# A change to a kernel

A Trainium2 kernel in Tile for eight cores. Each change is traced through the code before it is run; then its result is given, and at the end why.

## The inputs

From the reference program:

~~~python
D_MODEL = 2048
BATCH = 1
SEQ = 512
DEPTH = 1
HEAD_DIM = 64
A_HEADS = 8
A_WIDTH = A_HEADS * HEAD_DIM
DILATED_PAIRS = ((128, 1), (512, 4), (2048, 16))
B_WIDTH = 512
CONV_WIDTH = 31
C_Q_HEADS = 16
C_KV_HEADS = 2
C_WIDTH = C_Q_HEADS * HEAD_DIM
C_WINDOW = 128
MIX_WIDTH = A_WIDTH + B_WIDTH + C_WIDTH
IN_WIDTHS = (A_WIDTH, A_WIDTH, A_WIDTH,
             B_WIDTH, B_WIDTH,
             C_WIDTH, C_KV_HEADS * HEAD_DIM, C_KV_HEADS * HEAD_DIM)
IN_WIDTH = sum(IN_WIDTHS)
D_FF = -(-(8 * D_MODEL) // (3 * 256)) * 256
BLOCK = 128
EPS = 1e-6
kernel_name = "hybrid_dilated_conformer_swa_sink_block"
_drawn_inputs = setup_float32
def setup_float32(seed: int = 0) -> dict:
    key = jax.random.key(0)
    ks = jax.random.split(key, 17)
    f32 = jnp.float32
    nrm = lambda k, shp: jax.random.normal(k, shp, dtype=f32)
    return {
        "x": nrm(ks[0], (BATCH, SEQ, D_MODEL)),
        "norm1_g": 1.0 + 0.02 * nrm(ks[1], (DEPTH, D_MODEL)),
        "w_in": nrm(ks[2], (DEPTH, D_MODEL, IN_WIDTH)) * D_MODEL ** -0.5,
        "a_q_g": 1.0 + 0.02 * nrm(ks[3], (DEPTH, HEAD_DIM)),
        "a_k_g": 1.0 + 0.02 * nrm(ks[4], (DEPTH, HEAD_DIM)),
        "conv_w": nrm(ks[5], (DEPTH, CONV_WIDTH, B_WIDTH)) * CONV_WIDTH ** -0.5,
        "conv_b": 0.02 * nrm(ks[6], (DEPTH, B_WIDTH)),
        "conv_ln_g": 1.0 + 0.02 * nrm(ks[7], (DEPTH, B_WIDTH)),
        "conv_ln_b": 0.02 * nrm(ks[8], (DEPTH, B_WIDTH)),
        "c_q_g": 1.0 + 0.02 * nrm(ks[9], (DEPTH, HEAD_DIM)),
        "c_k_g": 1.0 + 0.02 * nrm(ks[10], (DEPTH, HEAD_DIM)),
        "c_sinks": 0.5 * nrm(ks[11], (DEPTH, C_Q_HEADS)),
        "w_out": nrm(ks[12], (DEPTH, MIX_WIDTH, D_MODEL)) * MIX_WIDTH ** -0.5,
        "norm2_g": 1.0 + 0.02 * nrm(ks[13], (DEPTH, D_MODEL)),
        "w_gate": nrm(ks[14], (DEPTH, D_MODEL, D_FF)) * D_MODEL ** -0.5,
        "w_up": nrm(ks[15], (DEPTH, D_MODEL, D_FF)) * D_MODEL ** -0.5,
        "w_down": nrm(ks[16], (DEPTH, D_FF, D_MODEL)) * D_FF ** -0.5,
    }
def setup_float32(seed=0):
    import zlib
    import numpy as np
    out = dict(_drawn_inputs(seed))
    spreads = {}
    factors = {'norm1_g': 6.191,
     'a_q_g': 8.0,
     'a_k_g': 8.0,
     'conv_b': 17.287,
     'conv_ln_g': 35.366,
     'conv_ln_b': 36.42,
     'c_q_g': 8.0,
     'c_k_g': 8.0,
     'c_sinks': 200.0,
     'norm2_g': 12.438}
    for name, (base, spread) in spreads.items():
        noise = np.random.default_rng([zlib.crc32(name.encode()), seed]).standard_normal(out[name].shape)
        drawn = base * np.exp(spread * noise) if base else spread * noise
        out[name] = __import__('jax').numpy.asarray(drawn.astype(out[name].dtype))
    for name, factor in factors.items():
        out[name] = (out[name] * factor).astype(out[name].dtype)
    return out
def setup_inputs():
    return {k: jnp.asarray(v).astype(jnp.bfloat16) for k, v in setup_float32(0).items()}
~~~

## The kernel

This version passes the check below. Parts that the changes do not touch are left out, as marked.

~~~python
import contextlib
import numpy as np
import ml_dtypes
import concourse.bass as bass
from concourse import mybir
BF = mybir.dt.bfloat16
F32 = mybir.dt.float32
FR = mybir.dt.float32r
A = mybir.AluOpType
AF = mybir.ActivationFunctionType
AX = mybir.AxisListType
EPS = 1e-6
NEG = -1e30
GROUP = [list(range(8))]
# ... lines 15 to 20 stand in the diff
        "conv_ln_b": (None, ALL),
        "c_sinks": (None, ALL),
        "w_out": (None, None, ALL),
        "norm2_g": (None, ALL),
# ... lines 25 to 31 left out
    ident = (i == j).astype(np.float32)
    ident2 = (i % 64 == np.arange(64)[None, :]).astype(np.float32)
    blk = (i // 64 == j // 64).astype(np.float32) / 64.0
# ... lines 35 to 45 left out
    t2 = np.concatenate(mC + hi + lo, 1)
    return t1.astype(ml_dtypes.bfloat16), t2.astype(ml_dtypes.bfloat16)
def kernel(tc, ins, outs):
    nc = tc.nc
    V, S, G, T = nc.vector, nc.scalar, nc.gpsimd, nc.tensor
# ... lines 51 to 53 left out
    t2d = nc.inline_tensor(t2np, name="tab2")
    dep_info = mybir.DependencyInfo(mybir.DependencyClass.Sync, mybir.DependencyReason.DATA)
    def after(a, b):
        tc.add_manual_dep(a.ins, b.ins.name, dep_info)
# ... lines 58 to 64 stand in the diff
            return pp.tile([128, 512], F32, name="bank", tag="bank")
        def bankb():
            return pp.tile([128, 1024], BF, name="bankb", tag="bank")
        t1 = cp.tile([128, 320], BF, name="t1")
        ident, ident2, blk = t1[:, 0:128], t1[:, 128:192], t1[:, 192:320]
        identr = cp.tile([128, 128], FR, name="identr")
        ones = cp.tile([128, 128], BF, name="ones")
        onesr = cp.tile([128, 128], FR, name="onesr")
        onesm = cp.tile([8, 64], F32, name="onesm")
        g1 = cp.tile([128, 16], F32, name="g1")
        vec = cp.tile([128, 8], F32, name="vec")
        ckg = cp.tile([128, 64], BF, name="ckg")
        sink = cp.tile([128, 2], BF, name="sink")
        qs = cp.tile([128, 2], F32, name="qs")
        skf = cp.tile([128, 2], F32, name="skf")
# ... lines 80 to 86 stand in the diff
        gC = [mp.tile([128, 8, 256], BF, name=f"gC{h}") for h in range(2)]
        x1 = mp.tile([128, 2, 512], BF, name="x1")
        x1g = [mp.tile([128, 2, 256], BF, name=f"x1g{h}") for h in range(2)]
        gX = [mp.tile([128, 8, 512], BF, name=f"gX{h}") for h in range(2)]
        st1 = [mp.tile([1, 512], F32, name="st1")] * 2
        gst1 = [mp.tile([8, 512], F32, name=f"gst1{h}") for h in range(2)]
        st2 = [mp.tile([1, 256], FR, name=f"st2{h}") for h in range(2)]
        gst2 = [mp.tile([8, 256], FR, name=f"gst2{h}") for h in range(2)]
        RB = [mp.tile([128, 256], F32, name=f"RB{h}") for h in range(2)]
        gA = [[mp.tile([128, 8, 256], BF, name=f"gA0{i}") for i in range(5)], []]
        gL = [mp.tile([128, 4, 256], BF, name="gL0"), None]
        cur = [None, 0]
        def bcast(dst, src, pattern="R p f -> S p R f", sizes=None):
# ... lines 100 to 106 stand in the diff
            S.activation(t, t, AF.Ln, bias=1.0)
            S.activation(t, t, AF.Exp, scale=-1.0)
        def sigmoid(dst, src, tmp):
            V.tensor_scalar(tmp, src, -43.0, None, A.max)
            sigmoid2(tmp)
        def fill(g, n):
            r = None
            for _ in range(n):
                r = next(g, None)
            return r
# ... lines 117 to 122 left out
        def gate_up(hf):
# ... lines 124 to 151 left out
            for i in range(6):
                pg = bank()
                n = 0
                for t in range(2 if i < 5 else 1):
                    c0 = t * 768 + i * 128 if i < 5 else 640
                    for k in range(16):
                        mm = T.matmul(pg[:, t * 256:(t + 1) * 256], wgu[:, k, c0:c0 + 128], gx[:, k, :], start=k == 0, stop=k == 15)
                        n += 1
                        if n % 2 == 0:
                            next(fin, None)
                        yield mm
                drain(fin)
# ... lines 164 to 384 stand in the diff
                    for e in range(2):
                        hs = slice(e * 64, e * 64 + 64)
                        V.scalar_tensor_tensor(qC[:, e, c], psC[hs, c], qs[hs, 1:2], r[hs, :], A.mult, A.mult)
                def qkA_norm(h, ps, r):
# ... lines 389 to 415 stand in the diff
                    ysq = wa.tile([64, 256], BF, name="ysq", bufs=1)
                    yo = wa.tile([64, 256], F32, name="yo", tag="t64")
                    S.activation(yo[:], yp[64:128, 0:256], AF.Identity, bias=vec[0:64, 4:5])
                    V.tensor_tensor(y[:], yp[0:64, 0:256], yo[:], A.add)
                    V.tensor_tensor(ysq[:], y[:], y[:], A.mult)
                    ys[h] = y, ysq
                def conv_send(h):
                    sp = bank()
                    for j, t in enumerate(ys[h]):
                        T.matmul(sp[0:1, j * 256:(j + 1) * 256], ones[0:64, 0:1], t[:], start=True, stop=True)
                    S.copy(st1[h][:], sp[0:1, :])
                    bcast(gst1[h][:], st1[h][:], "R p f -> S (R p) f")
                ln = {}
                def ln_a(h):
# ... lines 430 to 436 stand in the diff
                    S.activation(e2[hi, :], mu[0:64, 0:256], AF.Square)
                    V.tensor_tensor(e2[hi, :], mu[hi, 0:256], e2[hi, :], A.subtract)
                    V.tensor_scalar(e2[hi, :], e2[hi, :], 0.0, EPS, A.max, A.add)
                    S.activation(e2[hi, :], e2[hi, :], AF.Ln)
# ... lines 441 to 446 left out
                def ln_send(h):
                    bcast(gAB[h][64:128, :, :], mixAB[h][64:128, :])
                class Unit:
# ... lines 450 to 454 left out
                    def scores(self):
                        qb, nk, k0 = self.qb, self.nk, self.k0
                        self.sp = sp = bank()
                        if self.dil:
                            T.matmul(sp[:, 0:nk], identr[:], mskA[:, 512 - nk:512], start=True, stop=False)
                            T.matmul(sp[:, 0:nk], qA[:, qb * 128:(qb + 1) * 128], kA[:, 0:nk], start=False, stop=True)
                            return
# ... lines 462 to 468 stand in the diff
                        spv = self.sp[:, 0:H * nk].rearrange("p (h c) -> p h c", h=H)
                        negM = wa.tile([128, H], F32, name="negM" + tag)
                        V.tensor_reduce(negM[:], spv, AX.X, A.max, negate=True)
                        if not self.dil:
# ... lines 473 to 481 left out
                    def diag(self):
                        H, den = self.H, self.den
                        if not self.dil:
                            V.tensor_tensor(den[:], den[:], self.es[:], A.add)
                        V.reciprocal(den[:], den[:])
                        self.dg = wa.tile([128, H, 128], BF, name="dg" + "CA"[self.dil])
                        for h in range(H):
                            V.tensor_scalar(self.dg[:, h, :], ident, den[:, h:h + 1], None, A.mult)
                    def turn(self):
# ... lines 491 to 496 left out
                        self.pT = wa.tile([128, 512], BF, name="pT" + "CA"[self.dil], tag="pT", bufs=3)
                        n = nkb * H * 128
                        if self.dil:
                            V.tensor_copy(self.pT[:, 0:n], tp[:, 0:n])
                        else:
                            S.copy(self.pT[:, 0:n], tp[:, 0:n])
# ... lines 503 to 511 stand in the diff
                        V.tensor_copy(mixC[hf][h * 64:h * 64 + 64, :].rearrange("p (b c) -> p b c", b=2), opv[:, h])
                    bcast(gC[hf][:], mixC[hf][:])
                def outA(hf, op):
                    V.tensor_copy(mixAB[hf][0:64, :], op[0:64, 0:256])
                    bcast(gAB[hf][0:64, :, :], mixAB[hf][0:64, :])
                po = {}
                def o_windowed(hf):
# ... lines 519 to 526 stand in the diff
                            yield T.matmul(pm, wo[:, 1, k, m * 128:(m + 1) * 128], gC[hf][:, k, :], start=False, stop=False, skip_group_check=True)
                def o_rest(hf):
                    for m in range(2):
                        pm = po[hf][:, m * 256:(m + 1) * 256]
# ... lines 531 to 536 left out
                    sq1 = wp.tile([128, 512], BF, name="sq1", bufs=1)
# ... lines 538 to 540 left out
                def x1_stat(hf, sq1):
                    sps = bank()
                    for m in range(2):
                        T.matmul(sps[0:1, 0:256], ones[:, 0:1], sq1[:, m * 256:(m + 1) * 256], start=m == 0, stop=m == 1)
                    V.tensor_copy(st2[hf][:], sps[0:1, 0:256])
                    bcast(gst2[hf][:], st2[hf][:], "R p f -> S (R p) f")
                def rb_tile(hf):
                    rs2 = bank()
                    T.matmul(rs2[:, 0:256], onesr[0:8, :], gst2[hf][:], start=True, stop=True)
                    rt = wp.tile([128, 256], F32, name="rt", tag="sg")
# ... lines 551 to 683 stand in the diff
                paced(drain(oc1))
                paced(fill(gl, 12))
                drain(o_rest(1))
                with urgent():
                    sq1 = x1_send(1)
# ... lines 689 to 698 stand in the diff
            gO = [lp.tile([128, 8, 256], BF, name=f"gO{i}") for i in range(4)]
            wd = lp.tile([128, 8, 5, 256], BF, name="wd")
            wdl = lp.tile([128, 4, 256], BF, name="wdl")
# ... lines 702 to 707 left out
            coll2 = tc.collective(
                replica_groups=GROUP,
                shared_outs=[t[:] for t in gA[1] + [gL[1]] + gO],
                sems=11,
            )
            with coll2 as cc, tc.manual_schedule(engines={mybir.EngineType.PE, mybir.EngineType.DVE, mybir.EngineType.Activation}):
                cur[:] = [cc, 0]
                drain(gate_up(1))
# ... lines 716 to 733 left out
~~~

## The check

Each version is built for the chip and then run in the instruction-level simulator with its race detector on. The run must end, and the outputs must be finite and agree with the reference within bounds. A version can fail by a data race, a semaphore race, a deadlock, NaN or inf, wrong values, a read of memory that it has not written, or a refusal by the build. The simulator fills memory that was never written with NaN and refuses most reads of bytes that still belong to an earlier tile. Tile gives a tile its slot at its first write; tiles of one tag take their slots in the order in which the code first writes them, while other ready work may be reordered; a deadlock over slots is found when the kernel is built.

## Change 1, to the kernel above

~~~diff
--- before.py
+++ after.py
@@ -15,6 +15,7 @@
 ALL = ("core_a", "core_b", "hbm")
 def input_shard_spec():
     return {
+        "x": (None, ALL, None),
         "conv_w": (None, None, ALL),
         "conv_b": (None, ALL),
         "conv_ln_g": (None, ALL),
@@ -58,7 +59,7 @@
     cst = tc.sbuf_pool(name="cst", bufs=1)
     main = tc.sbuf_pool(name="main", bufs=1)
     wk = tc.sbuf_pool(name="wk", bufs=2)
-    stack = contextlib.ExitStack()
+    stack, stack0 = contextlib.ExitStack(), contextlib.ExitStack()
     psp = tc.psum_pool(name="psp", bufs=8)
     with cst as cp, main as mp, wk as wp, psp as pp:
         def bank():
@@ -80,7 +81,6 @@
         nsk = cp.tile([128, 2], F32, name="nsk")
         wo = mp.tile([128, 2, 8, 256], BF, name="wo")
         wgu = mp.tile([128, 16, 1408], BF, name="wgu")
-        xs = mp.tile([128, 4, 256], BF, name="xs")
         mixAB = [mp.tile([128, 256], BF, name=f"mixAB{h}") for h in range(2)]
         mixC = [mp.tile([128, 256], BF, name=f"mixC{h}") for h in range(2)]
         gAB = [mp.tile([128, 8, 256], BF, name=f"gAB{h}") for h in range(2)]
@@ -100,7 +100,10 @@
             cc = cur[0]
             s = cc.sems[cur[1]]
             cur[1] += 1
-            inc = cc.remote_dma_broadcast_einops(dst, src, remote_sem=s, repeat=pattern, sizes=sizes)
+            if pattern == "p s c":
+                inc = cc.remote_dma_broadcast_einops(dst, src, remote_sem=s, rearrange="R p S c -> S p R c")
+            else:
+                inc = cc.remote_dma_broadcast_einops(dst, src, remote_sem=s, repeat=pattern, sizes=sizes)
             cc.wait_inc(s, inc, acquire=[dst])
         def sigmoid2(t):
             S.activation(t, t, AF.Exp, scale=-1.0)
@@ -164,221 +167,208 @@
                 fin = finish(i, pg)
             drain(fin)
             yield
+        early = stack0.enter_context(tc.sbuf_pool(name="early", bufs=1))
+        ep = early
+        xs = ep.tile([64, 8, 256], BF, name="xs")
+        hT = [ep.tile([128, 8, 4, 64], BF, name=f"hT{c}") for c in range(4)]
+        kall = ep.tile([64, 8, 128], FR, name="kall")
+        vall = ep.tile([128, 8, 64], BF, name="vall")
         coll = tc.collective(
             replica_groups=GROUP,
-            shared_outs=[t[:] for t in gAB + gC + gst1 + gX + gst2 + gA[0] + [gL[0]]],
-            sems=18,
+            shared_outs=[t[:] for t in hT + [xs, kall, vall] + gAB + gC + gst1 + gX + gst2 + gA[0] + [gL[0]]],
+            sems=25,
         )
-        with tc.sbuf_pool(name="early", bufs=1) as ep, coll as cc:
+        with coll as cc:
             cur[:] = [cc, 0]
-            hT = ep.tile([128, 16, 512], BF, name="hT")
             w = ep.tile([128, 16, 576], BF, name="w")
-            t2 = ep.tile([128, 1280], BF, name="t2")
-            mskC, mskH, mskL = t2[:, 0:256], t2[:, 256:768], t2[:, 768:1280]
+            mskC = ep.tile([128, 256], BF, name="mskC")
             mskA = ep.tile([128, 512], FR, name="mskA")
-            g1s = ep.tile([16, 128], BF, name="g1s")
-            stg = ep.tile([32, 128], BF, name="stg")
-            cw = ep.tile([32, 64], BF, name="cw")
             w2 = ep.tile([128, 16], F32, name="w2")
             Wd = ep.tile([128, 16, 64], BF, name="Wd")
             hp = ep.tile([128, 544], BF, name="hp")
-            ss = ep.tile([128, 4], F32, name="ss")
-            ssp = ep.tile([128, 4], F32, name="ssp")
-            msx = ep.tile([128, 4], F32, name="msx")
-            e2x = ep.tile([128, 4], F32, name="e2x")
-            rs = ep.tile([128, 4], F32, name="rs")
-            kss = ep.tile([128, 4], F32, name="kss")
-            dgE = ep.tile([128, 4, 128], BF, name="dgE")
+            ss = ep.tile([128, 2], F32, name="ss")
+            RS = ep.tile([128, 64], F32, name="RS")
+            id2f = ep.tile([128, 64], F32, name="id2f")
+            epsT = ep.tile([128, 1], F32, name="epsT")
             qA = ep.tile([64, 512], FR, name="qA")
             kA = ep.tile([64, 512], FR, name="kA")
             qC = ep.tile([64, 2, 512], FR, name="qC")
-            kC = ep.tile([64, 512], FR, name="kC")
-            vAC = ep.tile([128, 4, 128], BF, name="vAC")
-            vA, vC = vAC[:, :, 0:64], vAC[:, :, 64:128]
-            ckn = ep.tile([128, 4, 64], FR, name="ckn")
-            xh = wgu[:].rearrange("p k c -> p (k c)")[:, 0:8192].rearrange("p (r c) -> p r c", r=4)
-            def x(rb, c0, c1):
-                return xh[:, rb, c0:c1]
+            vA = ep.tile([128, 4, 64], BF, name="vA")
+            wflat = wgu[:].rearrange("p k c -> p (k c)")
+            xo = wflat[:, 0:1024]
+            x2 = wflat[0:64, 1024:3072].rearrange("p (s c) -> p s c", s=8)
+            junk = wflat[:, 3072:4096]
+            hO = [wflat[:, 4096 + c * 256:4352 + c * 256] for c in range(4)]
+            mskH, mskL = wflat[:, 5120:5632], wflat[:, 5632:6144]
+            g1s, stg, cw = wflat[0:16, 6144:6272], wflat[0:32, 6272:6400], wflat[0:32, 6400:6464]
+            xv = ins["x"][0]
+            for h in range(2):
+                nc.sync.dma_start(out=xo[h * 64:h * 64 + 64, :].rearrange("p (c f) -> p c f", c=4),
+                                  in_=xv.rearrange("r (c h f) -> h r c f", h=2, f=256)[h])
             S.dma_start(out=t1[:], in_=t1d[:, :])
-            S.dma_start(out=g1s[:], in_=ins["norm1_g"][0].rearrange("(k p) -> k p", p=128))
-            G.memset(stg[:], 0.0)
-            G.memset(cw[:], 0.0)
+            S.dma_start(out=g1s, in_=ins["norm1_g"][0].rearrange("(k p) -> k p", p=128))
+            G.memset(stg, 0.0)
+            G.memset(cw, 0.0)
             V.memset(ones[:], 1.0)
             V.tensor_copy(onesr[:], ones[:])
             V.memset(onesm[:], 1.0 / 512)
+            V.memset(epsT[:], EPS)
             V.memset(hp[:], 0.0)
             pid = nc.sync.partition_id()
             kv = nc.sync.snap(pid // 4)
-            xv = ins["x"][0]
-            xr = xv.rearrange("(r p) c -> p r c", p=128)
+            pidT = nc.tensor.partition_id()
+            kvT = nc.tensor.snap(pidT // 4)
+            quT = nc.tensor.snap(pidT % 4)
             wi = ins["w_in"][0].rearrange("(k p) c -> p k c", p=128)
             def load_w(c0, off, n, k0=0, k1=16):
-                nc.sync.dma_start(out=w[:, k0:k1, c0:c0 + n], in_=wi[:, k0:k1, bass.ds(off, n)])
-            def load_x(c0, c1):
-                nc.sync.dma_start(out=xh[:, :, c0:c1], in_=xr[:, :, c0:c1])
-            load_x(0, 256)
-            load_x(256, 512)
-            load_x(512, 1024)
-            load_w(0, 1536 + pid * 64, 64, 0, 8)
-            load_w(64, 2048 + pid * 64, 64, 0, 8)
-            load_x(1024, 1536)
-            load_x(1536, 2048)
-            load_w(0, 1536 + pid * 64, 64, 8, 16)
-            load_w(64, 2048 + pid * 64, 64, 8, 16)
+                return nc.sync.dma_start(out=w[:, k0:k1, c0:c0 + n], in_=wi[:, k0:k1, bass.ds(off, n)])
+            def small(q, row, c0, nm):
+                q.dma_start(out=stg[row:row + 1, c0:c0 + 64], in_=ins[nm][0:1, :])
             G.dma_start(out=cw[0:31, :], in_=ins["conv_w"][0])
             G.dma_start(out=sink[:], in_=ins["c_sinks"][0:1, :].to_broadcast([128, 2]))
             G.dma_start(out=stg[0:2, :], in_=ins["norm2_g"][0].rearrange("(k p) -> k p", p=128))
-            def small(q, row, c0, nm):
-                q.dma_start(out=stg[row:row + 1, c0:c0 + 64], in_=ins[nm][0:1, :])
             small(G, 4, 0, "conv_b")
             small(G, 5, 0, "conv_ln_g")
             small(G, 6, 0, "conv_ln_b")
-            load_w(128, 2560 + pid * 128, 128, 0, 8)
-            load_w(128, 2560 + pid * 128, 128, 8, 16)
-            small(nc.sync, 3, 0, "c_q_g")
-            small(nc.sync, 3, 64, "c_q_g")
-            small(nc.sync, 2, 0, "a_q_g")
-            small(nc.sync, 2, 64, "a_k_g")
-            nc.sync.dma_start(out=ckg[:], in_=ins["c_k_g"][0:1, :].to_broadcast([128, 64]))
-            load_w(256, 1024 + pid * 64, 64)
-            load_w(320, 3712 + kv * 64, 64)
-            load_w(384, 3584 + kv * 64, 64)
+            for k0 in (0, 8):
+                load_w(0, 1536 + pid * 64, 64, k0, k0 + 8)
+                load_w(64, 2048 + pid * 64, 64, k0, k0 + 8)
+            small(S, 3, 0, "c_q_g")
+            small(S, 3, 64, "c_q_g")
+            small(S, 2, 0, "a_q_g")
+            small(S, 2, 64, "a_k_g")
+            small(S, 7, 0, "c_k_g")
+            gw = [[], [], [], []]
+            gw[0].append(load_w(128, 2560 + pid * 128, 128, 0, 8))
+            gw[2].append(load_w(128, 2560 + pid * 128, 128, 8, 16))
+            gw[3].append(load_w(320, 3584 + kv * 64, 64))
+            gw[3].append(load_w(384, 3712 + kv * 64, 64))
             load_w(448, pid * 64, 64)
             load_w(512, 512 + pid * 64, 64)
-            nc.sync.dma_start(out=t2[:], in_=t2d[:, :])
-            wov = ins["w_out"][0]
-            nc.sync.dma_start(out=wo[:, 1, :, :], in_=wov[1024:2048, :].rearrange("(r p) c -> p r c", p=128))
-            nc.sync.dma_start(out=xs[:], in_=xr[:, :, bass.ds(pid * 256, 256)])
-            nc.sync.dma_start(out=wo[0:64, 0, :, :], in_=wov[0:512, :].rearrange("(r p) c -> p r c", p=64))
-            nc.sync.dma_start(out=wo[64:128, 0, :, :], in_=wov[512:1024, :].rearrange("(r p) c -> p r c", p=64))
+            nc.sync.dma_start(out=x2, in_=xv.rearrange("r (s c) -> r s c", s=8))
+            load_w(256, 1024 + pid * 64, 64)
+            nc.sync.dma_start(out=wflat[:, 5120:6144], in_=t2d[:, 256:1280])
+            nc.sync.dma_start(out=mskC[:], in_=t2d[:, 0:256])
+            def hk(k, r0, n):
+                c, h, j = k // 4, (k // 2) % 2, k % 2
+                return hT[c][:, bass.ds(r0, n) if not isinstance(r0, int) else slice(r0, r0 + n), j * 2 + h, :]
+            def pr8(ap):
+                return ap.rearrange("p (r f) -> p r f", f=64)
             with tc.manual_schedule(engines={mybir.EngineType.PE, mybir.EngineType.DVE, mybir.EngineType.Activation}):
                 S.preload_act_table_set("natural_log_exp_and_others")
+                pb = bankb()
+                for c in range(8):
+                    T.transpose(pb[:, c * 128:(c + 1) * 128], xo[:, c * 128:(c + 1) * 128], ident)
+                V.tensor_copy(id2f[:], ident2)
+                S.activation(junk[:, 0:512], xo[:, 0:512], AF.Square, accum_out=ss[:, 0:1])
+                V.scalar_tensor_tensor(junk[:, 512:1024], xo[:, 512:1024], 1.0, xo[:, 512:1024], A.mult, A.mult, accum_out=ss[:, 1:2])
                 pv = bankb()
-                T.transpose(pv[:, 0:16], g1s[:, :], ident[0:16, 0:16])
+                T.transpose(pv[:, 0:16], g1s, ident[0:16, 0:16])
                 V.tensor_copy(g1[:], pv[:, 0:16])
-                ug = bank()
+                sb = bank()
+                for i in range(2):
+                    T.matmul(sb[:, 0:64], ss[:, i:i + 1].to_broadcast([128, 128]), id2f[:], start=i == 0, stop=i == 1)
+                S.activation(RS[:], sb[:, 0:64], AF.Ln, scale=1.0 / 2048, bias=epsT[:])
+                S.activation(RS[:], RS[:], AF.Exp, scale=-0.5)
                 for c in range(4):
                     for j in range(2):
-                        pb = bankb()
-                        for i in range(2):
-                            k = c * 4 + j * 2 + i
-                            for rb in range(4):
-                                T.transpose(pb[:, i * 512 + rb * 128:i * 512 + (rb + 1) * 128], x(rb, k * 128, (k + 1) * 128), ident)
-                        for i in range(2):
-                            k = c * 4 + j * 2 + i
-                            pi = pb[:, i * 512:(i + 1) * 512]
-                            if j == 0:
-                                V.tensor_scalar(hT[:, k, :], pi, g1[:, k:k + 1], None, A.mult)
-                            else:
-                                S.activation(hT[:, k, :], pi, AF.Copy, scale=g1[:, k:k + 1])
-                    if c < 3:
-                        V.scalar_tensor_tensor(x(3, c * 512, c * 512 + 512), x(3, c * 512, c * 512 + 512), 1.0, x(3, c * 512, c * 512 + 512), A.mult, A.mult,
-                                               accum_out=ssp[:, c:c + 1])
+                        for h in range(2):
+                            o = ((c * 2 + j) * 2 + h) * 64
+                            k = c * 4 + h * 2 + j
+                            d = V.scalar_tensor_tensor(hO[c][:, (j * 2 + h) * 64:(j * 2 + h) * 64 + 64], pb[:, o:o + 64], g1[:, k:k + 1], RS[:], A.mult, A.mult)
+                    bcast(hT[c][:].rearrange("p r k f -> p r (k f)"), hO[c][:])
+                    for f in gw[c]:
+                        after(f, d)
+                bcast(xs[:], x2, "p s c")
+                ug, psC = bank(), bank()
+                tp_ = bankb()
+                for c in range(4):
+                    for ps, c0 in ((ug, 0), (psC, 128)):
+                        for k in range(c * 4, c * 4 + 4):
+                            T.matmul(pr8(ps[:]), w[:, k, c0:c0 + 128], hk(k, 0, 8), start=k == 0, stop=k == 15)
                     if c == 1:
-                        for k in range(8):
-                            T.matmul(ug[:], w[:, k, 0:128], hT[:, k, :], start=k == 0, stop=False)
-                S.activation(x(0, 0, 2048), x(0, 0, 2048), AF.Square, accum_out=ss[:, 0:1])
-                V.scalar_tensor_tensor(x(1, 0, 2048), x(1, 0, 2048), 1.0, x(1, 0, 2048), A.mult, A.mult, accum_out=ss[:, 1:2])
-            def row_stats(h):
-                c = slice(h * 2, h * 2 + 2)
-                V.tensor_scalar(msx[:, c], ss[:, c], 1.0 / 2048, EPS, A.mult, A.add)
-                S.activation(rs[:, c], msx[:, c], AF.Ln)
-                S.activation(rs[:, c], rs[:, c], AF.Exp, scale=-0.5)
-                V.tensor_scalar(e2x[:, c], msx[:, c], EPS, None, A.mult)
-                V.tensor_tensor(dgE[:, c, :], ident.unsqueeze(1).to_broadcast([128, 2, 128]), e2x[:, c].unsqueeze(2).to_broadcast([128, 2, 128]), A.mult)
-            with tc.manual_schedule(engines={mybir.EngineType.PE, mybir.EngineType.DVE, mybir.EngineType.Activation}):
-                row_stats(0)
-                for k in range(8, 16):
-                    T.matmul(ug[:], w[:, k, 0:128], hT[:, k, :], start=False, stop=k == 15)
-                def proj(c0, n0, n1):
+                        T.transpose(tp_[0:64, 32:64], cw, ident[0:32, 0:32])
+                        T.transpose(tp_[:, 0:32], stg, ident[0:32, 0:32])
+                V.tensor_scalar(w2[0:64, :], tp_[0:64, 32:64:2], 1.0, None, A.mult)
+                V.tensor_scalar(w2[64:128, :], tp_[0:64, 33:64:2], 1.0, None, A.mult)
+                G.tensor_tensor(Wd[:], ident2.unsqueeze(1).to_broadcast([128, 16, 64]),
+                                w2[:].unsqueeze(2).to_broadcast([128, 16, 64]), A.mult)
+                V.tensor_copy(vec[:], tp_[:, 0:8])
+                V.tensor_scalar(qs[:], vec[:, 2:4], 0.125, None, A.mult)
+                V.tensor_copy(identr[:], ident)
+                V.tensor_copy(skf[:], sink[:])
+                V.tensor_scalar(nsk[:], sink[:], -1.0, None, A.mult)
+                wa = stack.enter_context(tc.sbuf_pool(name="wa", bufs=2, reuse_waits="tile"))
+                def gate(h):
+                    c = slice(h * 256, h * 256 + 256)
+                    th = wa.tile([64, 256], F32, name="th", tag="t64")
+                    sigmoid(th[:], ug[64:128, c], th[:])
+                    V.tensor_tensor(hp[0:64, 30 + h * 256:30 + h * 256 + 256], th[:], ug[0:64, c], A.mult)
+                    a, b = (0, 286) if h == 0 else (285, 543)
+                    V.tensor_copy(hp[64:128, a:b], hp[0:64, a + 1:b + 1])
+                gate(0)
+                G.tensor_tensor(mskA[:], mskH, mskL, A.add)
+            with tc.manual_schedule(engines={mybir.EngineType.PE}):
+                wgv = ins["w_gate"][0].rearrange("(k p) c -> p k c", p=128)
+                wuv = ins["w_up"][0].rearrange("(k p) c -> p k c", p=128)
+                wov = ins["w_out"][0]
+                gu2 = []
+                for k8 in (slice(0, 4), slice(4, 8)):
+                    gu2.append(nc.sync.dma_start(out=wo[:, 1, k8, :], in_=wov[1024:2048, :].rearrange("(r p) c -> p r c", p=128)[:, k8, :]))
+                for h, k8 in ((0, slice(0, 8)), (64, slice(0, 8))):
+                    gu2.append(nc.sync.dma_start(out=wo[h:h + 64, 0, :, :], in_=wov[h * 8:h * 8 + 512, :].rearrange("(r p) c -> p r c", p=64)))
+                for kc in (0, 1):
+                    k8 = slice(kc * 8, kc * 8 + 8)
+                    gu2.append(nc.sync.dma_start(out=wgu[:, k8, 0:256], in_=wgv[:, k8, 0:256]))
+                for kc in (0, 1):
+                    k8 = slice(kc * 8, kc * 8 + 8)
+                    gu2.append(nc.sync.dma_start(out=wgu[:, k8, 768:1024], in_=wuv[:, k8, 0:256]))
+                for kc in range(4):
+                    k4 = slice(kc * 4, kc * 4 + 4)
+                    gu2.append(nc.sync.dma_start(out=wgu[:, k4, 256:704], in_=wgv[:, k4, 256:704]))
+                for kc in range(4):
+                    k4 = slice(kc * 4, kc * 4 + 4)
+                    gu2.append(nc.sync.dma_start(out=wgu[:, k4, 1024:1408], in_=wuv[:, k4, 256:640]))
+                gu2.append(nc.sync.dma_start(out=wgu[:, :, 704:768], in_=wuv[:, :, 640:704]))
+                def paced(inst, n=1):
+                    for _ in range(n):
+                        if gu2:
+                            after(gu2.pop(0), inst)
+                def proj(c0, r0):
                     ps = bank()
                     for k in range(16):
-                        yield T.matmul(ps[:, 0:n1 - n0], w[:, k, c0:c0 + 128], hT[:, k, n0:n1], start=k == 0, stop=k == 15)
+                        yield T.matmul(pr8(ps[:, 0:256]), w[:, k, c0:c0 + 128], hk(k, r0, 4), start=k == 0, stop=k == 15)
                     yield ps
-                def vck(h2):
+                def ckv():
+                    ps = bank()
+                    for k in range(16):
+                        yield T.matmul(pr8(ps[:, 0:128]), w[:, k, 320:448], hk(k, quT * 2, 2), start=k == 0, stop=k == 15)
+                    yield ps
+                def va():
                     pr = bank()
-                    prv = pr[:, 0:384].rearrange("p (b c) -> p b c", b=2)
-                    for b in range(2):
-                        rb = h2 * 2 + b
+                    for rb in range(4):
                         for k in range(16):
-                            yield T.matmul(prv[:, b, :], hT[:, k, rb * 128:(rb + 1) * 128], w[:, k, 256:448], start=k == 0, stop=k == 15)
-                    yield prv
+                            for e in range(2):
+                                mm = T.matmul(pr[e * 64:e * 64 + 64, rb * 64:rb * 64 + 64], hT[k // 4][:, rb * 2 + e, (k % 2) * 2 + (k // 2) % 2, :], w[:, k, 256:320], start=k == 0, stop=k == 15)
+                            yield mm
+                    yield pr
                 def conv(h):
                     yp = bank()
                     for i in range(16):
                         e = (i % 2) * 64
                         yield T.matmul(yp[e:e + 64, 0:256], Wd[:, i, :], hp[:, h * 256 + 2 * i:h * 256 + 2 * i + 256], start=i < 2, stop=i > 13)
                     yield yp
-                pc = proj(128, 0, 512)
-                fill(pc, 14)
-                tp_ = bankb()
-                T.transpose(tp_[0:64, 32:64], cw[:, :], ident[0:32, 0:32])
-                T.transpose(tp_[:, 0:32], stg[:, :], ident[0:32, 0:32])
-                V.tensor_scalar(w2[0:64, :], tp_[0:64, 32:64:2], 1.0, None, A.mult)
-                V.tensor_scalar(w2[64:128, :], tp_[0:64, 33:64:2], 1.0, None, A.mult)
-                G.tensor_tensor(Wd[:], ident2.unsqueeze(1).to_broadcast([128, 16, 64]),
-                                w2[:].unsqueeze(2).to_broadcast([128, 16, 64]), A.mult)
-                V.tensor_copy(vec[:], tp_[:, 0:8])
-                wb = {}
-                def gate_a(h):
-                    c = slice(h * 256, h * 256 + 256)
-                    dgR = wa.tile([128, 2, 128], FR, name="dgR", tag="f1k", bufs=4)
-                    V.tensor_tensor(dgR[:], ident.unsqueeze(1).to_broadcast([128, 2, 128]), rs[:, h * 2:h * 2 + 2].unsqueeze(2).to_broadcast([128, 2, 128]), A.mult)
-                    rsb = bank()
-                    T.matmul(rsb[:, 0:256], onesr[:], dgR[:].rearrange("p a b -> p (a b)"), start=True, stop=True)
-                    RSB = wa.tile([128, 256], F32, name="RSB", tag="f1k", bufs=4)
-                    S.copy(RSB[:], rsb[:, 0:256])
-                    ugs = wa.tile([128, 256], F32, name="ugs", tag="f1k", bufs=4)
-                    V.tensor_tensor(ugs[:], ug[:, c], RSB[:], A.mult)
-                    th = wa.tile([64, 256], F32, name="th", tag="t64")
-                    sigmoid(th[:], ugs[64:128, :], th[:])
-                    wb[h] = ugs, th
-                def gate_b(h):
-                    ugs, th = wb.pop(h)
-                    V.tensor_tensor(hp[0:64, 30 + h * 256:30 + h * 256 + 256], th[:], ugs[0:64, :], A.mult)
-                    a, b = (0, 286) if h == 0 else (285, 543)
-                    V.tensor_copy(hp[64:128, a:b], hp[0:64, a + 1:b + 1])
-                wa = stack.enter_context(tc.sbuf_pool(name="wa", bufs=2, reuse_waits="tile"))
-                gate_a(0)
-                S.activation(x(2, 0, 2048), x(2, 0, 2048), AF.Square, accum_out=ss[:, 2:3])
-                V.scalar_tensor_tensor(x(3, 1536, 2048), x(3, 1536, 2048), 1.0, x(3, 1536, 2048), A.mult, A.mult, accum_out=ssp[:, 3:4])
-                V.tensor_reduce(ss[:, 3:4], ssp[:], AX.X, A.add)
-                fill(pc, 2)
-                psC = fill(pc, 1)
-                V.tensor_scalar(qs[:], vec[:, 2:4], 0.125, None, A.mult)
-                V.tensor_copy(identr[:], ident)
-                V.tensor_copy(skf[:], sink[:])
-                V.tensor_scalar(nsk[:], sink[:], -1.0, None, A.mult)
-                gate_b(0)
-                row_stats(1)
-            with tc.manual_schedule(engines={mybir.EngineType.PE}):
-                wgv = ins["w_gate"][0].rearrange("(k p) c -> p k c", p=128)
-                wuv = ins["w_up"][0].rearrange("(k p) c -> p k c", p=128)
-                gu2 = []
-                for kc in (1, 0):
-                    k8 = slice(kc * 8, kc * 8 + 8)
-                    gu2.append(nc.sync.dma_start(out=wgu[:, k8, 0:256], in_=wgv[:, k8, 0:256]))
-                    gu2.append(nc.sync.dma_start(out=wgu[:, k8, 768:1024], in_=wuv[:, k8, 0:256]))
-                for kc in (3, 2, 1, 0):
-                    k4 = slice(kc * 4, kc * 4 + 4)
-                    gu2.append(nc.sync.dma_start(out=wgu[:, k4, 256:704], in_=wgv[:, k4, 256:704]))
-                    gu2.append(nc.sync.dma_start(out=wgu[:, k4, 1024:1408], in_=wuv[:, k4, 256:640]))
-                gu2.append(nc.sync.dma_start(out=wgu[:, :, 704:768], in_=wuv[:, :, 640:704]))
-                def paced(inst, n=1):
-                    for _ in range(n):
-                        if gu2:
-                            after(gu2.pop(0), inst)
-                def sq_of(ps, c):
-                    sq = wa.tile([128, 256], BF, name="sq")
-                    S.activation(sq[:], ps[:, c], AF.Square)
+                def sq_of(ps, n):
+                    sq = wa.tile([128, n], BF, name=f"sq{n}")
+                    S.activation(sq[:], ps[:, 0:n], AF.Square)
                     return sq
-                def norm_stat(sq, h):
+                def norm_stat(sq, n, b):
                     mp_ = bank()
-                    T.matmul(mp_[:, 0:256], ones[:], dgE[:, h * 2:h * 2 + 2, :].rearrange("p a b -> p (a b)"), start=True, stop=False)
-                    T.matmul(mp_[:, 0:256], blk, sq[:], start=False, stop=True)
-                    r = wa.tile([128, 256], F32, name="qr", tag="f1k", bufs=4)
-                    S.activation(r[:], mp_[:, 0:256], AF.Ln)
-                    S.activation(r[:], r[:], AF.Exp, scale=-0.5)
+                    q = b.shape[0]
+                    T.matmul(mp_[0:q, 0:n], b, sq[0:q, 0:n], start=True, stop=True)
+                    r = wa.tile([128, n], F32, name=f"qr{n}", tag="f1k", bufs=3)
+                    S.activation(r[0:q, :], mp_[0:q, 0:n], AF.Ln, bias=epsT[0:q, :])
+                    S.activation(r[0:q, :], r[0:q, :], AF.Exp, scale=-0.5)
                     return r
                 def qC_norm(h, r):
                     c = slice(h * 256, h * 256 + 256)
@@ -389,27 +379,22 @@
                     c = slice(h * 256, h * 256 + 256)
                     V.scalar_tensor_tensor(qA[:, c], ps[0:64, 0:256], qs[0:64, 0:1], r[0:64, :], A.mult, A.mult)
                     V.scalar_tensor_tensor(kA[:, c], ps[64:128, 0:256], vec[64:128, 2:3], r[64:128, :], A.mult, A.mult)
-                def ck_norm(h2, prv):
-                    for b in range(2):
-                        rb = h2 * 2 + b
-                        ks = wa.tile([128, 64], BF, name="ks")
-                        S.activation(ks[:], prv[:, b, 128:192], AF.Square, accum_out=kss[:, rb:rb + 1])
-                    kh = kss[:, h2 * 2:h2 * 2 + 2]
-                    V.scalar_tensor_tensor(kh, kh, 1.0 / 64, e2x[:, h2 * 2:h2 * 2 + 2], A.mult, A.add)
-                    S.activation(kh, kh, AF.Ln)
-                    S.activation(kh, kh, AF.Exp, scale=-0.5)
-                    for b in range(2):
-                        rb = h2 * 2 + b
-                        V.scalar_tensor_tensor(ckn[:, rb, :], prv[:, b, 128:192], kss[:, rb:rb + 1], ckg[:], A.mult, A.mult)
-                def ck_T(h2):
-                    kp = bank()
-                    for b in range(2):
-                        T.matmul(kp[0:64, b * 128:(b + 1) * 128], ckn[:, h2 * 2 + b, :], identr[:], start=True, stop=True)
-                    S.copy(kC[:, h2 * 256:h2 * 256 + 256], kp[0:64, 0:256])
-                def v_copy(h2, prv):
-                    for b in range(2):
-                        rb = h2 * 2 + b
-                        V.tensor_scalar(vAC[:, rb, :], prv[:, b, 0:128], rs[:, rb:rb + 1], None, A.mult)
+                def ck_sq(pk):
+                    sqk = wa.tile([64, 128], BF, name="sqk", bufs=1)
+                    S.activation(sqk[:], pk[0:64, 0:128], AF.Square)
+                    cvs = wa.tile([128, 128], BF, name="cvs", bufs=1)
+                    V.tensor_copy(cvs[64:128, :], pk[64:128, 0:128])
+                    return sqk, cvs
+                def ck_send(pk, sqk, cvs):
+                    r = norm_stat(sqk, 128, blk[0:64, 0:64])
+                    ckn = wa.tile([64, 128], FR, name="ckn", bufs=1)
+                    V.scalar_tensor_tensor(ckn[:], pk[0:64, 0:128], vec[0:64, 7:8], r[0:64, :], A.mult, A.mult)
+                    bcast(kall[:], ckn[:])
+                    tv = bankb()
+                    T.transpose(tv[:, 0:64], cvs[64:128, :], ident[64:128, 64:128])
+                    cvn = wa.tile([128, 64], BF, name="cvn", bufs=1)
+                    S.copy(cvn[:], tv[:, 0:64])
+                    bcast(vall[:], cvn[:])
                 ys = {}
                 def conv_stat(h, yp):
                     y = wa.tile([64, 256], BF, name="y")
@@ -430,7 +415,7 @@
                     mu = bank()
                     T.matmul(mu[0:64, 0:256], onesm[:], gst1[h][:, 0:256], start=True, stop=True)
                     T.matmul(mu[64:128, 0:256], onesm[:], gst1[h][:, 256:512], start=True, stop=True)
-                    e2 = wa.tile([128, 256], F32, name="e2", tag="f1k", bufs=4)
+                    e2 = wa.tile([128, 256], F32, name="e2", tag="f1k", bufs=3)
                     hi = slice(64, 128)
                     msq = wa.tile([64, 256], F32, name="msq", tag="t64")
                     var = wa.tile([64, 256], F32, name="var", tag="t64")
@@ -462,7 +447,7 @@
                         for h in range(2):
                             T.matmul(sp[:, h * nk:(h + 1) * nk], ident, mskC[:, 256 - nk:256], start=h == 0, stop=False, skip_group_check=True)
                         for h in range(2):
-                            T.matmul(sp[:, h * nk:(h + 1) * nk], qC[:, h, qb * 128:(qb + 1) * 128], kC[:, k0 * 128:k0 * 128 + nk],
+                            T.matmul(sp[:, h * nk:(h + 1) * nk], qC[:, h, qb * 128:(qb + 1) * 128], kall[:].rearrange("p r f -> p (r f)")[:, bass.ds(kvT * 512 + k0 * 128, nk)],
                                      start=False, stop=h == 1, skip_group_check=True)
                     def exps(self):
                         H, nk, tag = self.H, self.nk, "CA"[self.dil]
@@ -503,9 +488,8 @@
                     def values(self, op):
                         n, H, nkb = self.H * 128, self.H, self.nk // 128
                         c = (self.qb % 2) * n
-                        vv = vA if self.dil else vC
                         for kb in range(nkb):
-                            T.matmul(op[0:64, c:c + n], vv[:, self.k0 + kb, :], self.pT[:, kb * n:kb * n + n], start=kb == 0, stop=kb == nkb - 1)
+                            T.matmul(op[0:64, c:c + n], vA[:, kb, :] if self.dil else vall[:].rearrange("p r f -> p (r f)")[:, bass.ds(kvT * 256 + (self.k0 + kb) * 64, 64)], self.pT[:, kb * n:kb * n + n], start=kb == 0, stop=kb == nkb - 1)
                 def outC(hf, op):
                     opv = op[0:64, :].rearrange("p (b h c) -> p h b c", b=2, h=2)
                     for h in range(2):
@@ -519,8 +503,8 @@
                     p = po[hf] = bank()
                     for m in range(2):
                         pm = p[:, m * 256:(m + 1) * 256]
-                        for b in range(2):
-                            T.matmul(pm[:, b * 128:(b + 1) * 128], xs[:, hf * 2 + b, m * 128:(m + 1) * 128], ident, start=m + b == 0, stop=False, skip_group_check=True)
+                        for b in range(4):
+                            T.matmul(pm[:, b * 64:(b + 1) * 64], xs[:, hf * 4 + b, m * 128:(m + 1) * 128], ident[0:64, 0:64], start=m + b == 0, stop=False, skip_group_check=True)
                     for m in range(2):
                         pm = p[:, m * 256:(m + 1) * 256]
                         for k in range(8):
@@ -551,133 +535,116 @@
                     V.tensor_scalar(rt[:], rs2[:, 0:256], 1.0 / 2048, EPS, A.mult, A.add)
                     S.activation(rt[:], rt[:], AF.Ln)
                     S.activation(RB[hf][:], rt[:], AF.Exp, scale=-0.5)
-                c0_ = slice(0, 256)
-                c1_ = slice(256, 512)
-                cv0, cv1 = conv(0), conv(1)
-                v0, v1 = vck(0), vck(1)
-                a0, a1 = proj(448, 0, 256), proj(448, 256, 512)
                 C = [Unit(qb, False) for qb in range(4)]
                 D = [Unit(qb, True) for qb in range(4)]
+                gck, a0, a1, gva, cv0, cv1 = ckv(), proj(448, 0), proj(448, 4), va(), conv(0), conv(1)
                 def urgent():
                     return tc.high_priority()
-                sqc = sq_of(psC, c0_)
-                paced(fill(v0, 16))
-                r = norm_stat(sqc, 0)
-                qC_norm(0, r)
+                paced(fill(gck, 16))
+                pk = fill(gck, 1)
+                with urgent():
+                    sqk, cvs = ck_sq(pk)
+                sqc = [sq_of(psC[:, h * 256:h * 256 + 256], 256) for h in range(2)]
+                paced(fill(a0, 8))
+                with urgent():
+                    ck_send(pk, sqk, cvs)
+                gate(1)
+                for h in range(2):
+                    qC_norm(h, norm_stat(sqc[h], 256, blk))
+                paced(fill(a0, 8))
+                psA = fill(a0, 1)
+                with urgent():
+                    sqa = sq_of(psA, 256)
                 paced(fill(cv0, 16))
                 yp = fill(cv0, 1)
                 with urgent():
                     conv_stat(0, yp)
-                paced(fill(v0, 16))
-                prv = fill(v0, 1)
-                with urgent():
-                    ck_norm(0, prv)
+                paced(fill(gva, 16))
+                with urgent():
+                    qkA_norm(0, psA, norm_stat(sqa, 256, blk))
+                paced(fill(gva, 16))
+                with urgent():
                     conv_send(0)
-                gate_a(1)
-                sqc = sq_of(psC, c1_)
-                r = norm_stat(sqc, 1)
-                qC_norm(1, r)
-                gate_b(1)
-                V.tensor_tensor(mskA[:], mskH, mskL, A.add)
-                fill(a0, 11)
-                with urgent():
-                    ck_T(0)
-                paced(fill(a0, 5))
-                psA = fill(a0, 1)
-                with urgent():
-                    sqa = sq_of(psA, c0_)
                     C[0].scores()
                     C[1].scores()
                     C[0].exps()
                     C[1].exps()
-                    r = norm_stat(sqa, 0)
-                    qkA_norm(0, psA, r)
-                    v_copy(0, prv)
-                paced(fill(v1, 24))
-                with urgent():
-                    C[0].diag()
-                    C[0].turn()
-                    ln_a(0)
-                fill(v1, 4)
+                paced(fill(a1, 8))
                 with urgent():
                     D[0].scores()
                     D[1].scores()
+                    C[0].diag()
                     C[1].diag()
-                    C[1].turn()
-                op = bank()
-                with urgent():
-                    C[0].values(op)
                     D[0].exps()
                     D[1].exps()
-                paced(fill(v1, 4))
-                prv1 = fill(v1, 1)
-                with urgent():
+                paced(fill(a1, 8))
+                psA1 = fill(a1, 1)
+                sqa1 = sq_of(psA1, 256)
+                paced(fill(gva, 32))
+                pva = fill(gva, 1)
+                with urgent():
+                    V.tensor_copy(vA[:], pva[:, 0:256].rearrange("p (b c) -> p b c", b=4))
+                    C[0].turn()
+                    C[1].turn()
+                    ln_a(0)
+                    D[0].diag()
+                    D[1].diag()
+                qkA_norm(1, psA1, norm_stat(sqa1, 256, blk))
+                op = bank()
+                paced(fill(cv1, 8))
+                with urgent():
+                    C[0].values(op)
                     C[1].values(op)
                     outC(0, op)
-                    D[0].diag()
                     D[0].turn()
-                paced(fill(a1, 6))
-                with urgent():
-                    D[1].diag()
                     D[1].turn()
-                op = bank()
-                fill(a1, 2)
-                with urgent():
-                    D[0].values(op)
-                fill(a1, 8)
-                psA1 = fill(a1, 1)
-                with urgent():
-                    D[1].values(op)
-                    outA(0, op)
-                    ln_send(0)
-                ck_norm(1, prv1)
                 paced(fill(cv1, 8))
-                sqa = sq_of(psA1, c0_)
-                v_copy(1, prv1)
-                ck_T(1)
-                fill(cv1, 8)
                 yp = fill(cv1, 1)
-                r = norm_stat(sqa, 1)
-                qkA_norm(1, psA1, r)
+                conv_stat(1, yp)
                 C[2].scores()
                 C[3].scores()
-                conv_stat(1, yp)
+                op = bank()
+                with urgent():
+                    D[0].values(op)
+                    D[1].values(op)
+                    ln_send(0)
+                    outA(0, op)
                 C[2].exps()
                 C[3].exps()
                 oc0 = o_windowed(0)
-                paced(fill(oc0, 16))
+                D[2].scores()
+                paced(fill(oc0, 8))
                 conv_send(1)
                 C[2].diag()
+                C[3].diag()
                 C[2].turn()
+                paced(fill(oc0, 8))
+                C[3].turn()
+                D[3].scores()
                 with urgent():
                     drain(o_rest(0))
                     sq1 = x1_send(0)
                 op = bank()
-                C[3].diag()
                 C[2].values(op)
-                C[3].turn()
-                D[2].scores()
-                D[3].scores()
-                with urgent():
-                    x1_stat(0, sq1)
                 C[3].values(op)
                 outC(1, op)
+                with urgent():
+                    x1_stat(0, sq1)
                 D[2].exps()
                 D[3].exps()
                 ln_a(1)
                 D[2].diag()
                 D[3].diag()
-                gl = gate_up(0)
-                paced(fill(gl, 8))
+                ln_send(1)
                 D[2].turn()
                 D[3].turn()
-                rb_tile(0)
                 op = bank()
                 D[2].values(op)
-                paced(fill(gl, 12))
                 D[3].values(op)
                 outA(1, op)
-                ln_send(1)
+                gl = gate_up(0)
+                paced(fill(gl, 12))
+                rb_tile(0)
                 paced(fill(gl, 12))
                 oc1 = o_windowed(1)
                 paced(fill(gl, 12))
@@ -689,10 +656,11 @@
                 paced(fill(gl, 10))
                 with urgent():
                     x1_stat(1, sq1)
-                paced(fill(gl, 30))
+                paced(fill(gl, 30), 20)
                 rb_tile(1)
                 drain(gl)
             stack.close()
+        stack0.close()
         with tc.sbuf_pool(name="late", bufs=1, reuse_waits="tile") as lp:
             gA[1] = [lp.tile([128, 8, 256], BF, name=f"gA1{i}") for i in range(5)]
             gL[1] = lp.tile([128, 4, 256], BF, name="gL1")
~~~

### Trace

1. The diff in order.
 - Spec: `x` becomes sharded on its rows, 64 per core.
 - `stack0` added. `xs` leaves `main`.
 - `bcast` gains the `"p s c"` branch, an all-to-all.
 - New shared tiles: `hT[0..3]` [128,8,4,64], `xs` [64,8,256], `kall` [64,8,128], `vall` [128,8,64]. `sems` goes from 18 to 25.
 - `wgu` becomes scratch through `wflat`: `xo`, `x2`, `junk`, `hO`, masks, `g1s`, `stg`, `cw`.
 - Row norm moves before the exchange (`sb`, `RS`). `row_stats`, `dgE`, `gate_a`, `gate_b` go.
 - `ckv`, `va`, `ck_send` replace `vck`, `ck_norm`, `ck_T`, `v_copy`. Tag `f1k` falls from 4 to 3 buffers.
 - `scores` and `values` read `kall` and `vall` at a PE register offset.
 - `o_windowed` takes four 64-row blocks. The main order and the `gu2` list (now 17 loads) are redone.

2. Semaphores. Does each `bcast` get its own? Old: gAB 4, gC 2, gst1 2, gX 2, gst2 2, gA0 and gL 6, which is 18. New: hT 4, xs 1, kall 1, vall 1, so 25. `sems=25` matches, and `cur[1] += 1` never reuses an index.

3. Input layout. `xo[h*64+r, c*256+f]` holds column c*512+h*256+f of row r; two DMAs fill all 128 partitions and 1024 columns. Transpose c of `xo` covers chunk c//2, j = c%2, and lands at columns c*128 with h*64+r inside. The copy reads `o = ((c*2+j)*2+h)*64` with `k = c*4+h*2+j`. For c=0, j=1, h=0, o=128 and k=1: columns 128..255, correct. For c=3, j=1, h=1, o=960 and k=15: columns 1920..2047, correct. `hk` uses `j*2+h` with h=(k//2)%2 and j=k%2, the same slot; `va` writes it as `(k%2)*2+(k//2)%2`, equal.

4. Row statistic. `ss[:,0]` and `ss[:,1]` cover the two halves of `xo`. The matmul gives the sum over p of ss[p]·[p%64==n], which is ss[n]+ss[n+64], the whole row of 2048, on every output partition. `id2f`, `epsT` and `ss` are written beforehand. F32 with F32 operands is what `onesm` with `gst1` already uses. `RS` multiplies each token column, with one PSUM input (`pb`) and one SBUF input (`RS`), so the Trainium skill's limit of one PSUM tensor input per VectorE instruction holds. Since `hT` is now normalised, the plain `bias=epsT` in `norm_stat` and the unscaled `ug` and `pva` are consistent.

5. Scratch in `wflat`. Ranges: xo 0–1024, x2 1024–3072, junk 3072–4096, hO 4096–5120, masks 5120–6144, g1s, stg and cw to 6464. They are disjoint. `stg` and `cw` get a full memset before the row DMAs, so no unwritten byte is transposed. Row 7 of `stg` becomes `vec[:,7]`, the key gain used as `vec[0:64, 7:8]`. Can the gate loads overwrite `hO` or `x2` too early? Load 5 covers flat 4224–4480, inside `hO`. The loads are traced after the broadcasts, on the same tile `wgu`, so the write-after-read is visible to the tracker. A rewritten broadcast source is already present in `st1`, one tile sent twice. How the sender's completion is tracked is not printed; nothing shown breaks it.

6. `gw` dependencies. `after(f, d)` holds a weight load behind the last `hO` copy of its chunk. Copies need only `xo`, `g1` and `RS`, whose loads stand ahead on the queues, so there is no cycle. `psC` for k 0–3 needs `gw[0]`, and k 8 up needs `gw[2]`; both are released before any `hT` arrival is needed.

7. `ckv`. Core pid takes tokens (pid%4)*128 through `ds(quT*2, 2)` and head pid//4 from w columns 320:448, where 320:384 is K (3584) and 384:448 is V (3712). Rank R lands in `kall[:, R, :]`, and R = kv*4+qu, so the flat index kv*512+token matches `kvT * 512 + k0 * 128`. For V, kv*256+(k0+kb)*64 matches. At kvT=1, k0=2, nk=256 the end is 1024, the exact edge. The V transpose reads `cvs[64:128]`, its only written rows, against `ident[64:128, 64:128]`, an identity.

8. `va` banks. For each rb and k, two matmuls write partitions 0–63 and 64–127 of one bank with `start=k == 0`. Does the second start clear the first group? The skill's zero region is the bank times the written quadrants: 0–1 against 2–3, hence independent. The next rb's start clears bits only, after the previous group has ended. Yields are 64 plus the bank; fills 16+16+32+1 agree.

9. All-to-all. `x2[r, s, c]` goes to rank s as `xs[r, R, c]`, x row R*64+r, columns s*256+c. `o_windowed` transposes block hf*4+b into columns b*64, with one start in the bank; later blocks find cleared bits and overwrite.

10. Convolution. `gate(1)` now precedes `conv(0)`. The changed cell is `hp[64:128, 285]`, read with tap 31, whose weight is the zeroed row of `cw`. Value unaffected and finite.

11. Pacing. Could a load wait on a matmul that needs it? Paced calls 1–4 release `wo`, used from call 12. Calls 5–8 release gate and up columns 0:256, and 9–13 come before `gl`. Calls 14, 15 and 16 follow gl matmuls 12, 24 and 36 and release columns 1024:1408, needed from matmul 81. Load 17 takes `paced(drain(oc1))` after 36 matmuls, and is needed from 161. Formerly 13 loads met 13 earlier calls, so this return value of `drain` is newly used; its body lies in unprinted lines. The call form implies an instruction.

12. Slots. `pT` has 3 buffers: the fourth (D1) needs C0's values, already issued; the sixth (C3) needs D0's values, issued; the eighth (D3) needs C2's, issued. `f1k` with 3: each `qr` and `e2` is consumed before two more are opened. `sq256` is freed by the preceding `norm_stat` matmuls. Banks: at most `pva`, `psA1` and four score banks are live beside short ones.

13. Space. Early is near 59,072 bytes against 56,736 plus the old `xs` 2,048; `wa` loses 1,024 for `f1k` and 256 for `ks`, and gains about 1,152. Net growth is a few hundred bytes at most.

14. Weighing. No certain fault emerged. The riskiest accesses are the gate loads over `hO` and `x2`, closed by tracking on the one tile `wgu`, and the PE register offsets into `kall` and `vall`, closed by the index match of step 7. What remains is unprinted: `drain`'s return and the builder's handling of PE registers. The forecast is a pass.

Verdict before the run: it passes the check (chance of passing: 73 in 100).

### Result

The version passed the check.

## Why change 1 passed

A near version deadlocked:

~~~text
concourse.bass_interp.DeadlockException: Deadlock detected!
Core 0, ins I-329, InstDMACopy from kernel.py::324 deadlocked waiting for instruction I-593, InstMatmult from kernel.py::339 to complete in instruction I-329
Core 0, ins I-330, InstDMACopy from kernel.py::327 deadlocked waiting for instruction I-659, InstMatmult from kernel.py::351 to complete in instruction I-330
Core 0, ins I-331, InstDMACopy from kernel.py::327 deadlocked waiting for instruction I-713, InstMatmult from kernel.py::358 to complete in instruction I-331
Core 0, ins I-332, InstDMACopy from kernel.py::327 deadlocked waiting for instruction I-737, InstMatmult from kernel.py::358 to complete in instruction I-332
[cut]
~~~

From that version to this one:

~~~diff
--- before.py
+++ after.py
@@ -308,4 +308,5 @@
                     V.tensor_copy(hp[64:128, a:b], hp[0:64, a + 1:b + 1])
                 gate(0)
+                G.tensor_tensor(mskA[:], mskH, mskL, A.add)
             with tc.manual_schedule(engines={mybir.EngineType.PE}):
                 wgv = ins["w_gate"][0].rearrange("(k p) c -> p k c", p=128)
@@ -548,9 +549,9 @@
                 with urgent():
                     ck_send(pk, sqk, cvs)
+                gate(1)
                 for h in range(2):
                     qC_norm(h, norm_stat(sqc[h], 256, blk))
                 paced(fill(a0, 8))
                 psA = fill(a0, 1)
-                G.tensor_tensor(mskA[:], mskH, mskL, A.add)
                 with urgent():
                     sqa = sq_of(psA, 256)
@@ -569,5 +570,4 @@
                     C[0].exps()
                     C[1].exps()
-                gate(1)
                 paced(fill(a1, 8))
                 with urgent():
~~~

Within this change the easiest place to break is the scratch inside `wgu`. `mskH` and `mskL` are `wflat[:, 5120:5632]` and `wflat[:, 5632:6144]`. Rows of `wgu` are 1408 wide, so these are k=3 columns 896 to 1407 and k=4 columns 0 to 511.

The passing version issues `G.tensor_tensor(mskA[:], mskH, mskL, A.add)` right after `gate(0)`, before any `gu2` load is traced. The weight loads then wait for that read.

The near version traced the add after all 17 loads, so the add became a reader of the loaded weights. Among its writers are load 10 (gate 256:704, k 4 to 7) and load 13 (up 1024:1408, k 0 to 3). `paced` holds these behind the tenth and thirteenth paced matmuls. `D[0].scores()`, which reads `mskA`, stands after the seventh call, so PE stops there.

The message fits: I-329, likely the eighth load, waits for I-593, the last matmul of the second `fill(a1, 8)`, and I-331, likely the tenth, waits for a `cv1` matmul. Had it run on, the masks would have been weights (not run).

The rule is Tile's dependency tracking: a read traced after a write depends on it; in the code `after` adds the matmul edge. No skill page decides it. The moved `gate(1)` plays no visible part.

On a chip. No chip run of this version is shown, and a pass in the simulator leaves that open.

The trace in hindsight. The forecast was right, but the deciding place was not closed. Step 5 lists "masks 5120–6144" and then asks only about `hO` and `x2`; no step sets the `mskA` add against the `gu2` loads, and step 11 tests only the weights' own readers. Step 13 is false in one number: "56,736" should be 56,768, with tiles padded to 32 bytes; the new total 59,072 is right, so growth stays small. The other counts, 25 semaphores, `k=15`, matmuls 81 and 161, and the `pT` slots, recount correctly. Step 11 rested on unprinted `drain`, step 5 on the unprinted tracking of broadcast sources; the pass settles both for the simulator, with the register offsets of step 7.

To carry over. When a change places scratch inside a buffer that paced loads later overwrite, list every reader of each scratch range and check that it is issued before the loads are traced, above all when the loads wait on matmuls behind that reader.
